# A change to a kernel

A Trainium2 kernel in raw Bass. Each change is traced through the code before it is run; then its result is given, and at the end why.

## The inputs

From the reference program:

~~~python
D_MODEL = 1024
BATCH = 1
SEQ = 512
DEPTH = 2
CTX_LEN = 256
GRID_W = 64
N_EVEN = (DEPTH + 1) // 2
N_ODD = DEPTH // 2
EPS = 1e-6
D_FOURIER = D_MODEL // 2
N_FOURIER_GROUPS = 4
FOURIER_GROUP_DIM = D_FOURIER // N_FOURIER_GROUPS
D_HYENA = D_MODEL // 2
HYENA_EMB_DIM = 33
HYENA_BANDS = (HYENA_EMB_DIM - 1) // 2
HYENA_FILTER_WIDTH = 64
HYENA_TARGET = 1e-2
HYENA_FAST_DECAY_PCT = 0.3
HYENA_SLOW_DECAY_PCT = 1.5
HYENA_MIN_DECAY = math.log(HYENA_TARGET) / HYENA_FAST_DECAY_PCT
HYENA_MAX_DECAY = math.log(HYENA_TARGET) / HYENA_SLOW_DECAY_PCT
MLA_HEADS = 16
Q_LORA_RANK = 256
KV_LORA_RANK = 128
QK_NOPE_DIM = 64
QK_ROPE_DIM = 32
V_HEAD_DIM = 64
QK_HEAD_DIM = QK_NOPE_DIM + QK_ROPE_DIM
ROPE_THETA = 10000.0
Q_BLOCK = 128
D_FF = 2816
N_MEM = 256
DA_HEADS = 4
DA_HEAD_DIM = 64
DA_V_DIM = 2 * DA_HEAD_DIM
DA_WIDTH = DA_HEADS * DA_V_DIM
HG_HEADS = 4
HG_DK = 128
HG_DV = 128
HG_WIDTH = HG_HEADS * HG_DV
HG_CHUNK = 64
HG_MIN_FORGET = 1e-20
MX_HEADS = 4
CONV_W = 3
def setup_inputs(seed=0):
    out = dict(first_inputs(seed))
    for name, value in second_inputs(seed + 1).items():
        if name != "x":
            out[name + "_2"] = value
    return out
def setup_inputs(seed=0):
    import zlib
    import numpy as np
    out = dict(_drawn_inputs(seed))
    spreads = {}
    factors = {'ctx': 3.252,
     'norm1': 7.996,
     'norm2': 33.733,
     'b_mod': 3.244,
     'ffn_conv_b': 64.0,
     'hy_conv_b': 8.0,
     'hy_filt_b1': 8.0,
     'hy_filt_b2': 8.0,
     'hy_filt_b3': 8.0,
     'hy_freq': 8.0,
     'mla_q_a_norm': 63.108,
     'mla_kv_a_norm': 64.0,
     'mla_q_norm': 58.258,
     'mla_k_norm': 64.0,
     'da_lambda_2': 3.129,
     'da_norm_g_2': 33.149,
     'hg_lb_fwd_2': 8.0,
     'hg_lb_bwd_2': 8.0,
     'hg_norm_g_2': 29.293,
     'conv_b_2': 6.651,
     'mem_2': 4.727,
     'w_mem_kv_2': 4.661}
    for name, (base, spread) in spreads.items():
        noise = np.random.default_rng([zlib.crc32(name.encode()), seed]).standard_normal(out[name].shape)
        drawn = base * np.exp(spread * noise) if base else spread * noise
        out[name] = __import__('jax').numpy.asarray(drawn.astype(out[name].dtype))
    for name, factor in factors.items():
        out[name] = (out[name] * factor).astype(out[name].dtype)
    return out
~~~

## The kernel

This version passes the check below. Parts that the changes do not touch are left out, as marked.

~~~python
import math
from contextlib import ExitStack
from functools import partial
import numpy as np
import concourse.bass as bass
from concourse import mybir
ALU = mybir.AluOpType
ACT = mybir.ActivationFunctionType
AX = mybir.AxisListType.X
F32 = mybir.dt.float32
F32R = mybir.dt.float32r
I32 = mybir.dt.int32
U8 = mybir.dt.uint8
D = 1024
S = 512
SC = 256
DFF = 2816
FT = DFF // 128
EPS = 1e-6
# ... lines 20 to 22 left out
SPLITS = 3
SLOT = 1024
NT = 8
ARENA = 27200
PCOLS = {}
# ... lines 28 to 34 left out
    PCOLS[_n] = _at
    _at += _w
NP = _at
ROWS = {"mla_q_norm": 0, "mla_k_norm": 96, "da_norm_g_2": 192, "hg_norm_g_2": 448, "da_lambda_2": 704}
# ... lines 39 to 43 left out
    def up(self, *key):
        self.n += 1
        if key:
            assert Steps.counted or key not in self.value, key
            self.value[key] = self.n
        return self.sem, 1
    def at(self, *key):
        if not Steps.counted:
            return self.sem, self.value.get(key, 0)
        return self.sem, self.value[key]
    def now(self):
        return self.sem, self.n
    def mark(self, *key):
        self.value[key] = self.n
# ... lines 58 to 73 left out
    def take(self, *key):
        b = next(x for x in self.turn if x not in self.kept)
        self.turn.remove(b)
        self.turn.append(b)
        self.former[key], self.holder[b] = self.holder[b], key
        self.place[key] = b
        return b
    def emptied(self, key, steps, *name):
        up = steps.up(*name)
        self.empty[key] = (steps.sem, steps.n)
        return up
    def free(self, *key):
        before = self.former[key]
        if before is None:
            return None, 0
        return self.empty[before] if Steps.counted else (None, 0)
# ... lines 90 to 97 left out
    def wait_ge(self, sem, value):
        if value > self.met.get(id(sem), 0):
            self.met[id(sem)] = value
            self.e.wait_ge(sem, value)
# ... lines 102 to 111 left out
        self.reciprocal, self.memset, self.copy_predicated = e.reciprocal, e.memset, e.copy_predicated
# ... lines 113 to 116 left out
        self.copy, self.activation, self.mul = e.copy, e.activation, e.mul
# ... lines 118 to 128 left out
    def raw(self, src, n, parts=128):
        if self.n == len(self.order):
            self.order.append((src, parts, n))
        self.n += 1
        return self.n - 1
# ... lines 134 to 138 left out
    def next(self):
        self.p += 1
        self.ask(self.p + SPLITS)
        return self.p - 1
    def here(self, name):
        at = self.beside.setdefault(self.n, [])
        if name not in at:
            at.append(name)
    def ap(self, r):
        src, parts, n = self.order[r]
        return self.tile[0:parts, r % SLOTS, 0:n]
    def landed(self, r):
        return self.sems[r % SLOTS], 16 * (r // SLOTS + 1)
    def frees(self, r, steps, *name):
        up = steps.up(*name)
        self.freed[r] = (steps.sem, steps.n)
        return up
# ... lines 156 to 159 left out
        self.key, self.units = key, units
        self.last, self.kt = units[-1][0], units[-1][2]
class Linear:
    def __init__(self, ring, name):
        self.ring, self.name, self.groups = ring, name, []
    def group(self, key, srcs):
        units = []
        for src, n, k0, k1 in srcs:
            units.append((len(self.ring.splits), k0, k1))
            self.ring.splits.append((src, n))
        self.groups.append(Group(key, units))
        return self
    def rows(self, src, n0, n1, kt, per=8, k0=0, kind="n"):
        for n in range(n0, n1):
            self.group((kind, n) if kind != "n" else n,
                       [(src[n][:, (k0 + a) * 128:(k0 + min(a + per, kt)) * 128], (min(a + per, kt) - a) * 128,
                         a, min(a + per, kt)) for a in range(0, kt, per)])
        return self
def last_of(gen):
    for _ in gen:
        pass
def program(nc, dr, out):
    ctx = ExitStack()
    with ctx:
        def sb(name, shape, dt=F32):
            return ctx.enter_context(nc.sbuf_tensor(name, shape, dt))
        def sem(name):
            return ctx.enter_context(nc.semaphore(name))
        X = sb("X", [128, 8, S])
        CX = sb("CX", [128, 8, SC])
        ringt = sb("ring", [128, SLOTS, SLOT])
        pv = sb("pv", [128, NP])
# ... lines 192 to 198 stand in the diff
        masks = sb("masks", [128, 5 * 128], U8)
        T = sb("T", [128, NT, 512])
        WH = sb("WH", [128, SPLITS, SLOT], F32R)
        WL = sb("WL", [128, SPLITS, SLOT], F32R)
# ... lines 203 to 206 left out
        HX = nc.alloc_sbuf_tensor_at("HX", [128, 8, 2, S], F32R, offset=base + 4 * 12288)
        HC = nc.alloc_sbuf_tensor_at("HC", [128, 8, 2, SC], F32R, offset=base + 4 * 20480)
        PS = [ctx.enter_context(nc.psum_tensor(f"ps{i}", [128, 512], F32)) for i in range(8)]
        bank = Banks()
        ring = Ring(ringt, [sem(f"ring{i}_landed") for i in range(SLOTS)])
# ... lines 212 to 215 left out
        split, mod, nm, lin, filt, four = (works[x] for x in ("split", "mod", "norm", "lin", "filt", "four"))
        hy, fw, mla, att, trn, da, mem, hg, st0 = (works[x] for x in ("hyena", "ffn", "mla", "att", "turn", "da", "mem",
                                                                     "hgrn", "start"))
# ... lines 219 to 221 left out
        def ps(*key):
            return PS[bank.place[key]]
        def col(name, i, parts=128):
            return pv[0:parts, PCOLS[name] + i:PCOLS[name] + i + 1]
        def buf(off, *dims):
            n = 1
            for d in dims:
                n *= d
            assert off + n <= ARENA, (off, n)
            a = AR[:, off:off + n]
            if len(dims) == 2:
                a = a.rearrange("p (a b) -> p a b", a=dims[0])
            elif len(dims) == 3:
                a = a.rearrange("p (a b c) -> p a b c", a=dims[0], b=dims[1])
            return a
# ... lines 237 to 240 left out
        halves = (hx, hc)
# ... lines 242 to 244 left out
        def ffn_plan(name, wname, dname, i, nst):
# ... lines 246 to 250 left out
            for p in range(len(sizes)):
# ... lines 252 to 254 left out
                L.rows(down, 0, 8, sizes[p], per=6, k0=L.bounds[p], kind=p)
                L.down_last.append(L.groups[-1].last)
            return L
# ... lines 258 to 264 stand in the diff
        for l_ in range(2):
            t_ = Linear(ring, f"tok{l_}")
# ... lines 267 to 321 left out
        def linear_pe(pe, L, ins, beside=None, groups=None, front=0):
# ... lines 323 to 351 left out
        def token_pe(pe, L, g, ready, beside=None):
            bs = [bank.take(L.name, g.key, t) for t in range(4)]
            for p, k0, k1 in g.units:
                assert ring.next() == p
                pe.wait_ge(*split.g.at("low", p))
                for k in range(k0, k1):
# ... lines 358 to 362 left out
                    for t in range(4):
                        tt = slice(t * 128, t * 128 + 128)
                        if k == 0:
                            pe.wait_ge(*bank.free(L.name, g.key, t))
                        pe.matmul(PS[bs[t]][:, :], xh[:, tt], high, k == 0, False)
                        pe.matmul(PS[bs[t]][:, :], xh[:, tt], low, False, False)
                        m = pe.matmul(PS[bs[t]][:, :], xl[:, tt], high, False, k == 7)
# ... lines 370 to 398 stand in the diff
                yield
# ... lines 400 to 427 stand in the diff
                d = sm[:, 80 + 8 * s:88 + 8 * s]
# ... lines 429 to 449 stand in the diff
                    act.wait_ge(*nm.v.at("first", name, k - 4 if k > 4 else 1))
                act.activation(T[:, 2 + k % 4 if k else r, 0:N], src(k), ACT.Square).then_inc(*nm.a.up("square", name, k))
        def first_sums_v(dve, name, N, r):
            dve.wait_ge(*nm.a.at("square", name, 0))
# ... lines 454 to 463 left out
        def total_pe(pe, name, acc, N, last, done, bname="sum"):
# ... lines 465 to 478 left out
                pool.tensor_copy(T[:, acc, 0:N], src).then_inc(*nm.g.up("add", name, k))
            else:
                pool.wait_ge(*nm.g.at("add", name, k - 1))
                pool.tensor_tensor(T[:, acc, 0:N], T[:, acc, 0:N], src, ALU.add).then_inc(*nm.g.up("add", name, k))
        def root_v(dve, name, N, DD, r, eps):
            dve.wait_ge(*nm.pe.at("total", name))
            dve.tensor_scalar(T[:, r, 0:N], ps("sum", name)[:, 0:N], 1.0 / DD, eps, ALU.mult,
                              ALU.add).then_inc(*bank.emptied(("sum", name), nm.v, "ms", name))
        def root_a(act, name, N, r):
            act.wait_ge(*nm.v.at("ms", name))
            act.activation(T[:, r, 0:N], T[:, r, 0:N], ACT.Sqrt).then_inc(*nm.a.up("root", name))
        def inverse_v(dve, name, N, r):
            dve.wait_ge(*nm.a.at("root", name))
            dve.reciprocal(T[:, r, 0:N], T[:, r, 0:N]).then_inc(*nm.v.up("inverse", name))
# ... lines 493 to 495 left out
        def mod_streams(name, i, part, gains):
            res = []
            for s in range(2):
                res.append(Stream(name + "xc"[s], lambda k, s=s: xs[s][:, k, :], (S, SC)[s],
                                  lambda k, s=s: sm[:, 80 + 8 * s + k:81 + 8 * s + k],
                                  lambda k, s=s: mods[i][:, part * 8 + k, s:s + 1], halves[s], r=s))
            return res
# ... lines 503 to 508 left out
        def parts_v(dve, name, sts, inplace=False):
# ... lines 510 to 534 left out
        def parts_a(act, name, sts, inplace=False):
# ... lines 536 to 550 left out
        def parts_g(pool, name, sts):
            for j, (k, s) in enumerate(part_items(sts)):
                if in_pool(sts, k, s, False):
                    hi, lo = sts[s].parts(k)
                    pool.wait_ge(*nm.a.at("high", name, j))
                    pool.tensor_tensor(lo, part_d(sts, j, k, s, False), hi,
                                       ALU.subtract).then_inc(*nm.g.up("low", name, j))
        def parts_done(name, sts, s, inplace=False):
            return lambda k: [(nm.g if in_pool(sts, k, s, inplace) else nm.v).at("low", name, k * len(sts) + s)]
        def roots_v(dve, sts):
            for q in sts:
# ... lines 562 to 573 stand in the diff
            if n >= 2:
                act.wait_ge(*nm.g.at("add", q.name + "2", n - 2))
            act.activation(T[:, 4 + n % 2, :], X[:, n, :], ACT.Square).then_inc(*nm.a.up("square", q.name, n))
# ... lines 577 to 584 left out
            mean = ps("mean", q.name)[:, :]
# ... lines 586 to 590 left out
            dve.scalar_tensor_tensor(T[:, 0, :], ps("sum", q.name + "2")[:, :], 1.0 / D, T[:, 2, :], ALU.mult,
                                     ALU.subtract).then_inc(*bank.emptied(("sum", q.name + "2"), nm.v))
            dve.wait_ge(*nm.v.now())
            dve.tensor_scalar(T[:, 0, :], T[:, 0, :], 0.0, LN_EPS, ALU.max, ALU.add).then_inc(*nm.v.up("ms", q.name))
# ... lines 595 to 597 left out
            act.mul(T[:, 1, :], ps("mean", q.name)[:, :], 1.0 / D).then_inc(*nm.a.up("mean", q.name))
# ... lines 599 to 971 left out
            eng.tensor_tensor(a, a, b, ALU.add).then_inc(*steps.up("half", i))
# ... lines 973 to 1015 left out
        def idft_a(act, s):
            L = LEN[s][0]
            act.wait_ge(*hy.v.at("rn"))
            for c in range(4):
                act.wait_ge(*hy.pe.at("idft", s, c))
                act.wait_ge(*hy.pe.at("dft", 1 + s, 3, 0))
                act.activation(last_tile(s, c).rearrange("p (t e) -> p e t", e=2),
                               ps("idft", s, c)[:, 0:L].rearrange("p (e t) -> p e t", e=2), ACT.Identity,
                               scale=rn[:, s, c:c + 1]).then_inc(*bank.emptied(("idft", s, c), hy.a, "last", s, c))
        def idft_v(dve, s):
            for c in range(4):
                t = last_tile(s, c)
                dve.wait_ge(*hy.a.at("last", s, c))
                dve.scalar_tensor_tensor(t, fbuf(O_VV, c, s), col("hy_bias", c), t, ALU.mult, ALU.add).then_inc(*hy.v.up())
                dve.wait_ge(*hy.v.now())
                dve.tensor_tensor(fbuf(O_X0, c, s), t, fbuf(O_X0, c, s), ALU.mult).then_inc(*hy.v.up("out", s, c))
        TILES = ((0, 0), (0, 1), (0, 2), (0, 3), (1, 0), (1, 1))
        def mixer_pe(pe, side):
# ... lines 1034 to 1040 stand in the diff
            next(side)
# ... lines 1042 to 1046 left out
            for i in range(3):
# ... lines 1048 to 1051 left out
                dft_pe(pe, i, 1, r)
# ... lines 1053 to 1059 stand in the diff
            for s in range(2):
                for kt in range(0, LEN[s][1], 2):
                    dve.wait_ge(*hy.pe.at("ut", s, kt))
# ... lines 1063 to 1069 stand in the diff
            next(side)
# ... lines 1071 to 1075 left out
            for i in range(3):
                dft_v(dve, i, 0)
                if i < 2:
                    next(side)
# ... lines 1080 to 1088 stand in the diff
            for s in range(2):
                for kt in range(1, LEN[s][1], 2):
# ... lines 1091 to 1097 stand in the diff
            next(side)
# ... lines 1099 to 1108 left out
            high_a(act, 1, range(4))
# ... lines 1110 to 1116 stand in the diff
            for s, kt in TILES:
# ... lines 1118 to 1132 left out
        def out_ready(s):
            return lambda k: [(trn.g if k < 4 else trn.v).at("low", k, s)]
# ... lines 1135 to 1140 stand in the diff
                    high_a(act, s, [k])
# ... lines 1142 to 1150 left out
                    dve.tensor_tensor(lo, y_of(k, s), hi, ALU.subtract).then_inc(*trn.v.up("low", k, s))
# ... lines 1152 to 1158 left out
                    pool.tensor_tensor(lo, y_of(k, s), hi, ALU.subtract).then_inc(*trn.g.up("low", k, s))
# ... lines 1160 to 1277 left out
        aq = buf(0, 2, 512)
        ckv = buf(1024, 768)
        kpe = buf(1792, 6, 32)
        qtok = buf(1984, 4, 384)
        ktok = buf(3520, 6, 384)
# ... lines 1283 to 1285 left out
        KT = [buf(9408, 4, 768), buf(16192, 4, 768)]
        VT = [buf(5824, 6, 256), CX[:, :, :].rearrange("p a b -> p (a b)")[:, 0:1536].rearrange("p (a b) -> p a b", a=6)]
        O1 = buf(20480, 4, 1024)
        Pb = buf(24576, 2, 768)
        scr = buf(26112, 768)
# ... lines 1291 to 1368 stand in the diff
            if extra != 1.0:
                dve.wait_ge(*W.v.now())
                dve.tensor_scalar(stat[:, 0:n], stat[:, 0:n], extra, None, ALU.mult).then_inc(*W.v.up())
            dve.wait_ge(*W.v.now())
            dve.tensor_tensor(x3, x3, stat[:, 0:n].unsqueeze(2).to_broadcast([128, n, w]), ALU.mult).then_inc(*W.v.up())
            dve.wait_ge(*W.v.now())
            dve.tensor_tensor(x3, x3, gain_row.unsqueeze(1).to_broadcast([128, n, w]), ALU.mult).then_inc(
                *W.v.up("normed", *name))
# ... lines 1377 to 1397 left out
        def turns(h):
            return [(qtok, range(4), lambda g: QT[g][0:96, h, :]),
# ... lines 1400 to 1406 stand in the diff
                b = bank.take("q", n, t)
                pe.wait_ge(*bank.free("q", n, t))
# ... lines 1409 to 1446 left out
        def heads_a(act, n):
            for t in range(4):
                act.wait_ge(*mla.pe.at("q", n, t))
                if n:
                    act.wait_ge(*mla.pe.at("turn", n - 1, 3, 2))
                act.copy(qtok[:, t, :], ps("q", n, t)[:, 0:384]).then_inc(*bank.emptied(("q", n, t), mla.a))
            yield
# ... lines 1454 to 1465 stand in the diff
                yield
                yield
                if x in (1, 4):
                    yield
            for h in range(4):
                heads_evict(act, act.copy, mla.a, n, h, 1)
                yield
            mla.a.mark("made", n)
        def heads_v(dve, n):
            yield
            dve.wait_ge(*mla.v.at("kpe"))
            for t in range(6):
                if n:
                    dve.wait_ge(*mla.pe.at("turn", n - 1, 3, 2))
                dve.tensor_copy(ktok[:, t, :].rearrange("p (h c) -> p h c", h=4)[:, :, 64:96],
                                kpe[:, t, :].unsqueeze(1).to_broadcast([128, 4, 32])).then_inc(*mla.v.up())
            yield
            q3 = qtok.rearrange("p t (h c) -> p (t h) c", h=4)
# ... lines 1484 to 1497 stand in the diff
# ... lines 1498 to 1584 left out
        def heads_attention(n):
            g = n % 2
            return Attention(n, lambda i: QT[g][0:96, i // 4, (i % 4) * 128:(i % 4) * 128 + 128],
                             lambda i: [KT[g][0:96, i // 4, 0:512], KT[g][0:96, i // 4, 512:768]],
                             lambda i, j: VT[g][:, j, (i // 4) * 64:(i // 4) * 64 + 64], SCALE,
                             lambda i: O1[:, i % 4, (4 * n + i // 4) * 64:(4 * n + i // 4) * 64 + 64], 64, Pb, PT,
# ... lines 1591 to 1598 stand in the diff
                for t in range(18):
                    for stage in range(3):
# ... lines 1601 to 1610 stand in the diff
                    scores_pe(pe, A, i)
                elif stage == 1:
# ... lines 1613 to 1619 stand in the diff
                    exp_v(dve, A, i)
                elif stage == 1:
# ... lines 1622 to 1635 stand in the diff
                pe.wait_ge(*bank.free("o", k))
                pe.wait_ge(*att.v.at("out", 3, 15))
                for t in range(4):
                    m = pe.transpose(PS[b][:, t * 128:t * 128 + 128], O1[:, t, k * 128:k * 128 + 128], ident[:, :])
# ... lines 1640 to 1645 stand in the diff
                act.copy(hx(k)[0], ps("o", k)[:, :]).then_inc(*trn.a.up("o", k))
# ... lines 1647 to 1872 left out
        def da_norm_v(dve, l):
            lam_init = 0.8 - 0.6 * math.exp(-0.3 * l)
            g0 = ROWS["da_norm_g_2"] + 128 * l
# ... lines 1876 to 1882 stand in the diff
                head_norm_a(act, da, ("d", l, h), 4, sm[:, 176:180])
# ... lines 1884 to 1889 left out
        rst = buf(26624, 512)
# ... lines 1891 to 2139 left out
        def recurrence(equal, level, far, out, finish):
# ... lines 2141 to 2154 left out
            for e in ends:
                last_of(e)
        def finish_v(dve, l, h):
# ... lines 2158 to 2164 stand in the diff
        def finish_a(act, l, h):
# ... lines 2166 to 2217 left out
        def tensor(pe):
# ... lines 2219 to 2227 left out
            last_of(side)
# ... lines 2229 to 2240 stand in the diff
            mla_out_pe(pe)
            sts = mod_streams("n3", 1, 3, "norm2")[0:1]
# ... lines 2243 to 2245 left out
            for l in range(2):
                ready = parts_done(ins_of[l].name, [ins_of[l]], 0, True)
# ... lines 2248 to 2260 left out
                ln_pe(pe, ln_2[l], lin.v.at("res", L_ffb[l].name, L_ffb[l].groups[-1].key, 0))
# ... lines 2262 to 2268 stand in the diff
            sts = mod_streams("n0", 0, 0, "norm1")
# ... lines 2270 to 2273 left out
            scales_v(dve, 0, "norm1", 1)
            parts_v(dve, "n0", sts)
# ... lines 2276 to 2294 stand in the diff
                tok_v(dve, l)
# ... lines 2296 to 2312 left out
        def scalar(act):
# ... lines 2314 to 2330 left out
            last_of(side)
            parts_a(act, "n0", sts)
# ... lines 2333 to 2348 stand in the diff
# ... lines 2349 to 2394 left out
        def sync(sp):
# ... lines 2396 to 2400 left out
            for r in range(len(ring.order) + 1):
                for name in ring.beside.get(r, ()):
                    if name == "inputs":
                        sp.dma_start(rows[:, :], dr["rows"]).then_inc(*lds["rows"])
                        sp.dma_start(sm[:, 64:68].bitcast(I32), dr["pos"]).then_inc(*lds["pos"])
                        sp.dma_start(sm[:, 68:76], dr["invf2"]).then_inc(*lds["invf"])
# ... lines 2407 to 2413 stand in the diff
                        sp.dma_start(CX[:, :, :], dr["memT"]).then_inc(*lds["mem0"])
                    else:
                        sp.wait_ge(*hg.pe.at("out", 0, 3))
                        sp.wait_ge(*hg.v.at("mix", 0, 3))
                        sp.dma_start(CX[:, :, :], dr["memT"]).then_inc(*lds["mem1"])
                if r < len(ring.order):
                    src, parts, n = ring.order[r]
# ... lines 2421 to 2470 left out
        tt = pos / np.float32(L - 1)
# ... lines 2472 to 2514 left out
        K, N = w.shape[-2:]
# ... lines 2516 to 2519 left out
        K, N = w.shape[-2:]
# ... lines 2521 to 2532 left out
    arr["rows"] = _np.tile(_np.concatenate([a[n].reshape(-1) for n in ROWS])[None, :], (128, 1))
# ... lines 2534 to 2551 left out
    arr["mla_w_a"] = tiled(a["mla_w_in"][0][:, :384])
    arr["mla_w_kpe"] = tiled(a["mla_w_in"][0][:, 384:416], 32)[0]
# ... lines 2554 to 2566 left out
    arrays, dr = {}, {}
# ... lines 2568 to 2570 left out
        dr[name] = nc.dram_tensor(f"in_{name}", v.shape, _mybir.dt.from_np(v.dtype), kind="ExternalInput").ap()
# ... lines 2572 to 2576 left out
~~~

## The check

Each version is built for the chip and then run in the instruction-level simulator with its race detector on. The run must end, and the outputs must be finite and agree with the reference within bounds. A version can fail by a data race, a semaphore race, a deadlock, NaN or inf, wrong values, a read of memory that it has not written, or a refusal by the build. The simulator fills memory that was never written with NaN and refuses most reads of bytes that still belong to an earlier tile.

## Change 1, to the kernel above

~~~diff
--- before.py
+++ after.py
@@ -192,7 +192,7 @@
         rows = sb("rows", [128, NROW])
         mods = [sb("mod0", [128, 48, 2]), sb("mod1", [128, 48, 2])]
         cs = sb("cs", [128, 8, 32])
-        pick = sb("pick", [128, 2])
+        pick = sb("pick", [128, 32])
         sm = sb("sm", [128, 256])
         ident = sb("ident", [128, 128])
         ones = sb("ones", [128, 128])
@@ -258,7 +258,7 @@
         L_in = Linear(ring, "fh_in").rows(dr["fh_w_in"], 0, 16, 8)
         L_out = Linear(ring, "fh_out").rows(dr["fh_w_out"], 0, 8, 8)
         L_ffn0 = ffn_plan("ffn0", "ffn_w_up", "ffn_w_down", 0, 2)
-        L_a = Linear(ring, "mla_a").rows(dr["mla_w_a"], 0, 3, 8).group("kpe", [(dr["mla_w_kpe"], 256, 0, 8)])
+        L_a = Linear(ring, "mla_a").rows(dr["mla_w_a"], 0, 3, 8)
         L_o = Linear(ring, "mla_o").rows(dr["mla_w_o"], 0, 8, 8)
         L_ffn1 = ffn_plan("ffn1", "ffn_w_up", "ffn_w_down", 1, 1)
         L_tok, L_mq, L_hg, L_hv, L_mix, L_ffb = [], [], [], [], [], []
@@ -370,29 +370,50 @@
                 m.then_inc(*split.pe.up("used", p))
                 if beside is not None:
                     next(beside, None)
+        PLACE = {c: i for i, c in enumerate((*range(0, 10), 12, 13, 14, 15, 10, 11, *range(16, 24)))}
+        def row_of(c):
+            return T[:, 6 + PLACE[c] % 2, :]
+        def rows_pe(pe, c):
+            b = bank.take("mod", c)
+            pe.wait_ge(*bank.free("mod", c))
+            for q in range(4):
+                r = ring.raw(dr["w_mod"][c // 12][c % 12][q], 1024)
+                pe.wait_ge(*ring.landed(r))
+                for j in range(2):
+                    k = 2 * q + j
+                    o = PS[b][32 * (k % 4):32 * (k % 4) + 32, :]
+                    m = pe.matmul(o, cs[:, k, :], ring.ap(r)[:, j * 512:j * 512 + 512], k < 4, k >= 4)
+                m.then_inc(*ring.frees(r, mod.pe, "row", c, q))
+        def turned_pe(pe, c, b, at):
+            pe.wait_ge(*mod.a.at("row", c))
+            for j in range(4):
+                o = PS[b][:, at + 2 * j:at + 2 * j + 2]
+                m = pe.matmul(o, row_of(c)[:, j * 128:j * 128 + 128], pick[:, 0:2], True, True)
+            m.then_inc(*mod.pe.up("turned", c))
+        def row_a(act, c):
+            act.wait_ge(*mod.pe.at("row", c, 3))
+            i = PLACE[c]
+            if i >= 2:
+                act.wait_ge(*mod.pe.at("turned", next(x for x in PLACE if PLACE[x] == i - 2)))
+            act.copy(row_of(c), ps("mod", c)[:, :]).then_inc(*bank.emptied(("mod", c), mod.a, "row", c))
+        def added_v(dve, key, c, n):
+            i, f = c // 12, c % 12
+            at = PCOLS["b_mod"] + 48 * i + 4 * f
+            dve.wait_ge(*mod.pe.at("turned", c + n - 1))
+            dve.tensor_tensor(mods[i][:, 4 * f:4 * f + 4 * n, :],
+                              ps(*key)[:, 0:8 * n].rearrange("p (a b) -> p a b", b=2),
+                              pv[:, at:at + 4 * n].unsqueeze(2).to_broadcast([128, 4 * n, 2]),
+                              ALU.add).then_inc(*bank.emptied(key, mod.v, "added", c))
         def adaln_pe(pe, chunks):
             def turned(c):
-                pe.wait_ge(*mod.a.at("row", c))
                 b = bank.take("mod_t", c)
                 pe.wait_ge(*bank.free("mod_t", c))
-                for j in range(4):
-                    m = pe.matmul(PS[b][:, 2 * j:2 * j + 2], T[:, 6 + c % 2, j * 128:j * 128 + 128], pick[:, :], True,
-                                  True)
-                m.then_inc(*mod.pe.up("turned", c))
+                turned_pe(pe, c, b, 0)
             before = None
             pe.wait_ge(*mod.a.at("cond"))
             pe.wait_ge(*mod.v.at("pick"))
             for c in chunks:
-                b = bank.take("mod", c)
-                pe.wait_ge(*bank.free("mod", c))
-                for q in range(4):
-                    r = ring.raw(dr["w_mod"][c // 12][c % 12][q], 1024)
-                    pe.wait_ge(*ring.landed(r))
-                    for j in range(2):
-                        k = 2 * q + j
-                        o = PS[b][32 * (k % 4):32 * (k % 4) + 32, :]
-                        m = pe.matmul(o, cs[:, k, :], ring.ap(r)[:, j * 512:j * 512 + 512], k < 4, k >= 4)
-                    m.then_inc(*ring.frees(r, mod.pe, "row", c, q))
+                rows_pe(pe, c)
                 if before is not None:
                     turned(before)
                 before = c
@@ -400,28 +421,31 @@
             turned(before)
         def adaln_a(act, chunks):
             for c in chunks:
-                act.wait_ge(*mod.pe.at("row", c, 3))
-                if c >= 2:
-                    act.wait_ge(*mod.pe.at("turned", c - 2))
-                act.copy(T[:, 6 + c % 2, :], ps("mod", c)[:, :]).then_inc(
-                    *bank.emptied(("mod", c), mod.a, "row", c))
+                row_a(act, c)
                 yield
         def adaln_v(dve, chunks):
-            def added(c):
-                i, f = c // 12, c % 12
-                at = PCOLS["b_mod"] + 48 * i + 4 * f
-                dve.wait_ge(*mod.pe.at("turned", c))
-                dve.tensor_tensor(mods[i][:, 4 * f:4 * f + 4, :],
-                                  ps("mod_t", c)[:, 0:8].rearrange("p (a b) -> p a b", a=4),
-                                  pv[:, at:at + 4].unsqueeze(2).to_broadcast([128, 4, 2]),
-                                  ALU.add).then_inc(*bank.emptied(("mod_t", c), mod.v, "added", c))
             before = None
             for c in chunks:
                 if before is not None:
-                    added(before)
+                    added_v(dve, ("mod_t", before), before, 1)
                 before = c
                 yield
-            added(before)
+            added_v(dve, ("mod_t", before), before, 1)
+        def some_pe(pe, c0, n):
+            b = bank.take("mod_n", c0)
+            pe.wait_ge(*bank.free("mod_n", c0))
+            for c in range(c0, c0 + n):
+                rows_pe(pe, c)
+                if c > c0:
+                    turned_pe(pe, c - 1, b, 8 * (c - 1 - c0))
+            turned_pe(pe, c, b, 8 * (c - c0))
+        def some_a(act, c0, n, waits=()):
+            for done in waits:
+                act.wait_ge(*done)
+            for c in range(c0, c0 + n):
+                row_a(act, c)
+        def some_v(dve, c0, n):
+            added_v(dve, ("mod_n", c0), c0, n)
         def scales_v(dve, i, name, part):
             dve.wait_ge(*mod.v.now())
             for s in range(2):
@@ -429,21 +453,6 @@
                 dve.scalar_tensor_tensor(d, mods[i][:, part * 8:part * 8 + 8, s], 1.0,
                                          pv[:, PCOLS[name] + 8 * i:PCOLS[name] + 8 * i + 8],
                                          ALU.add, ALU.mult).then_inc(*nm.v.up())
-        def squares_a(act, name, src, N, KT, waits=()):
-            for k in range(KT):
-                for done in waits:
-                    act.wait_ge(*done)
-                if k >= 4:
-                    act.wait_ge(*nm.pe.at("sum", name, k - 4))
-                act.activation(T[:, 2 + k % 4, 0:N], src(k), ACT.Square).then_inc(*nm.a.up("square", name, k))
-        def squares_pe(pe, name, N, KT):
-            b = bank.take("sum", name)
-            pe.wait_ge(*bank.free("sum", name))
-            for k in range(KT):
-                pe.wait_ge(*nm.a.at("square", name, k))
-                pe.matmul(PS[b][:, 0:N], ones[:, :], T[:, 2 + k % 4, 0:N], k == 0,
-                          k == KT - 1).then_inc(*nm.pe.up("sum", name, k))
-            nm.pe.mark("total", name)
         def first_sums_a(act, name, src, N, r):
             for k in range(8):
                 if k >= 4:
@@ -562,12 +571,14 @@
                 root_v(dve, q.name, q.N, D, q.r, EPS)
             for q in sts:
                 inverse_v(dve, q.name, q.N, q.r)
-        def norm_v(dve, name, sts):
+        def norm_v(dve, name, sts, c0, n):
             roots_v(dve, sts)
             parts_v(dve, name, sts)
-        def norm_a(act, name, sts):
+            some_v(dve, c0, n)
+        def norm_a(act, name, sts, c0, n):
             for q in sts:
                 root_a(act, q.name, q.N, q.r)
+            some_a(act, c0, n, [nm.pe.at("total", q.name) for q in sts])
             parts_a(act, name, sts)
         def ln_sums_a(act, q, n, done):
             act.wait_ge(*done)
@@ -1034,7 +1045,6 @@
             for s in range(2):
                 turn_u_pe(pe, s)
             next(side)
-            next(side)
             tb = tables_pe(pe)
             for s, kt in TILES:
                 tile_pe(pe, tb, s, kt)
@@ -1053,7 +1063,6 @@
                 next(side)
             idft_pe(pe, 0)
             next(side)
-            next(side, None)
             idft_pe(pe, 1)
             last_of(side)
         def mixer_v(dve, side):
@@ -1063,7 +1072,6 @@
                     dve.tensor_copy(ut[s][:, kt, :], ps("ut", s, kt)[:, :]).then_inc(
                         *bank.emptied(("ut", s, kt), hy.v, "ut", s, kt))
                 hy.v.mark("ut", s)
-            next(side)
             next(side)
             for s, kt in TILES:
                 tile_v(dve, s, kt)
@@ -1080,9 +1088,8 @@
                 dft_v(dve, i, 1)
                 product_v(dve, i)
                 next(side)
+            idft_v(dve, 0)
             next(side)
-            idft_v(dve, 0)
-            next(side, None)
             idft_v(dve, 1)
             last_of(side)
         def mixer_a(act, side):
@@ -1091,7 +1098,6 @@
                     act.wait_ge(*hy.pe.at("ut", s, kt))
                     act.copy(ut[s][:, kt, :], ps("ut", s, kt)[:, :]).then_inc(*bank.emptied(("ut", s, kt), hy.a))
                 hy.a.mark("ut", s)
-            next(side)
             next(side)
             for s, kt in TILES:
                 tile_a(act, s, kt)
@@ -1110,7 +1116,6 @@
             idft_a(act, 0)
             next(side)
             high_a(act, 0, range(4))
-            next(side, None)
             idft_a(act, 1)
             last_of(side)
         def mixer_g(pool):
@@ -1135,6 +1140,7 @@
         def out_pe(pe):
             linear_pe(pe, L_out, lambda g: [(halves[s], (S, SC)[s], out_ready(s)) for s in range(2)], front=2)
             totals_pe(pe, ["n1x", "n1c"])
+            some_pe(pe, 10, 2)
         def out_a(act):
             for k in range(4, 8):
                 for s in range(2):
@@ -1291,78 +1297,87 @@
         st = sm[:, 224:256]
         st2 = sm[:, 160:184]
         SCALE = 96 ** -0.5
-        SMALL = (("qa", 2, 512, 256, 0), ("kv", 1, 512, 128, 1), ("kvc", 1, 256, 128, 0))
-        def small_src(name):
-            if name == "qa":
-                return lambda k: aq[:, k, :]
-            return lambda k: ckv[:, 0:512] if name == "kv" else ckv[:, 512:768]
+        sq, KP = buf(7360, 4, 512), buf(9408, 768)
+        epsq, rkv = sm[:, 200:204], sm[:, 204:210]
         def low_rank_pe(pe):
             sts = mod_streams("n2", 1, 0, "norm1")
             def ready(s):
                 return parts_done("n2", sts, s)
-            linear_pe(pe, L_a, lambda g: [(halves[s], (S, SC)[s], ready(s)) for s in range(1 + (g.key == 2))],
-                      groups=L_a.groups[0:3], front=2)
-            g = L_a.groups[3]
-            p = ring.next()
-            pe.wait_ge(*split.g.at("low", p))
-            b = bank.take("kpe")
-            pe.wait_ge(*bank.free("kpe"))
+            linear_pe(pe, L_a, lambda g: [(halves[s], (S, SC)[s], ready(s)) for s in range(1 + (g.key == 2))], front=2)
+            r = ring.raw(dr["mla_w_kpe"], 256)
+            pe.wait_ge(*ring.landed(r))
+            bs = [bank.take("kpe", i) for i in range(2)]
+            for i, (N, parts) in enumerate(((S, HX), (SC, HC))):
+                pe.wait_ge(*bank.free("kpe", i))
+                for half in range(2):
+                    for x in range(2):
+                        for j in range(4):
+                            k = 4 * half + j
+                            m = pe.matmul(PS[bs[i]][32 * j:32 * j + 32, 0:N], ring.ap(r)[:, k * 32:k * 32 + 32], parts[:, k, x, :].bitcast(F32),
+                                          half == 0 and x == 0, half == 1 and x == 1)
+            m.then_inc(*ring.frees(r, mla.pe, "kpe rows"))
+            b = bank.take("stat")
+            pe.wait_ge(*bank.free("stat"))
+            pe.wait_ge(*mla.a.at("low"))
+            for t in range(4):
+                for k in range(2):
+                    pe.matmul(PS[b][:, t:t + 1], sq[:, k, t * 128:t * 128 + 128], ones[:, 0:1], k == 0, k == 1)
             for t in range(6):
-                for k in range(8):
-                    src = (HX, HC)[t // 4]
-                    tt = slice((t % 4) * 128, (t % 4) * 128 + 128)
-                    c = slice(k * 32, k * 32 + 32)
-                    o = PS[b][:, t * 32:t * 32 + 32]
-                    pe.matmul(o, src[:, k, 0, tt], WH[:, p % SPLITS, c], k == 0, False)
-                    pe.matmul(o, src[:, k, 0, tt], WL[:, p % SPLITS, c], False, False)
-                    m = pe.matmul(o, src[:, k, 1, tt], WH[:, p % SPLITS, c], False, k == 7)
-            m.then_inc(*split.pe.up("used", p))
-            for name, KT_, N, DD, r in SMALL:
-                squares_pe(pe, name, N, KT_)
+                m = pe.matmul(PS[b][:, 4 + t:5 + t], sq[:, 2 + t // 4, t % 4 * 128:t % 4 * 128 + 128], ones[:, 0:1], True, True)
+            m.then_inc(*mla.pe.up("stat"))
+            b = bank.take("kpe_t")
+            pe.wait_ge(*bank.free("kpe_t"))
+            pe.wait_ge(*mla.a.at("kpe"))
+            for t in range(6):
+                m = pe.matmul(PS[b][:, t * 32:t * 32 + 32], KP[:, t * 128:t * 128 + 128], pick[:, :], True, True)
+            m.then_inc(*mla.pe.up("kpe"))
         def low_rank_a(act):
             for g in L_a.groups:
                 cast_to(act, g.last + 2)
-                if g.key == "kpe":
-                    continue
                 act.wait_ge(*split.pe.at("used", g.last))
+                gain = col("mla_q_a_norm", g.key) if g.key < 2 else col("mla_kv_a_norm", 0)
                 for s in range(1 + (g.key == 2)):
+                    N = (S, SC)[s]
+                    o = ps(L_a.name, g.key, s)[:, 0:N]
                     dst = aq[:, g.key, :] if g.key < 2 else ckv[:, 0:512] if s == 0 else ckv[:, 512:768]
-                    act.copy(dst, ps(L_a.name, g.key, s)[:, 0:(S, SC)[s]]).then_inc(
-                        *bank.emptied((L_a.name, g.key, s), mla.a))
+                    act.activation(sq[:, g.key + s, 0:N], o, ACT.Square).then_inc(*mla.a.up())
+                    act.activation(dst, o, ACT.Identity, scale=gain).then_inc(*bank.emptied((L_a.name, g.key, s), mla.a))
+                mla.a.mark("low")
+            act.wait_ge(*mla.pe.at("kpe rows"))
+            for i, N in enumerate((S, SC)):
+                act.copy(KP[:, i * S:i * S + N], ps("kpe", i)[:, 0:N]).then_inc(*bank.emptied(("kpe", i), mla.a))
+            mla.a.mark("kpe")
             cast_to(act, g.last + 3)
-            act.wait_ge(*mla.a.now())
-            before = ()
-            for name, KT_, N, DD, r in SMALL:
-                squares_a(act, name, small_src(name), N, KT_, before)
-                before = [nm.pe.at("sum", name, KT_ - 1)]
-            for name, KT_, N, DD, r in SMALL:
-                root_a(act, name, N, r)
+            act.wait_ge(*mla.v.at("mean kv"))
+            act.activation(rkv, rkv, ACT.Sqrt).then_inc(*mla.a.up("root kv"))
         def low_rank_v(dve):
-            dve.wait_ge(*split.pe.at("used", L_a.groups[3].last))
-            dve.tensor_copy(kpe, ps("kpe")[:, 0:192].rearrange("p (a b) -> p a b", a=6)).then_inc(
-                *bank.emptied(("kpe",), mla.v, "kpe"))
-            for name, KT_, N, DD, r in SMALL:
-                src = small_src(name)
-                root_v(dve, name, N, DD, r, EPS)
-                inverse_v(dve, name, N, r)
-                dve.wait_ge(*nm.v.now())
-                for k in range(KT_):
-                    gain = col("mla_q_a_norm", k) if name == "qa" else col("mla_kv_a_norm", 0)
-                    dve.scalar_tensor_tensor(src(k), src(k), gain, T[:, r, 0:N], ALU.mult, ALU.mult).then_inc(*nm.v.up())
-            nm.v.mark("small")
+            dve.wait_ge(*mla.pe.at("stat"))
+            dve.tensor_scalar(rkv, ps("stat")[:, 4:10], 1.0 / 128, EPS, ALU.mult, ALU.add).then_inc(*mla.v.up("mean kv"))
+            dve.tensor_scalar(epsq, ps("stat")[:, 0:4], EPS / 256, EPS * EPS, ALU.mult, ALU.add).then_inc(
+                *bank.emptied(("stat",), mla.v))
+            dve.wait_ge(*mla.pe.at("kpe"))
+            dve.tensor_copy(kpe, ps("kpe_t")[:, 0:192].rearrange("p (a b) -> p a b", a=6)).then_inc(
+                *bank.emptied(("kpe_t",), mla.v, "kpe"))
+            dve.wait_ge(*mla.a.at("root kv"))
+            dve.reciprocal(rkv, rkv).then_inc(*mla.v.up("small"))
         def low_rank_g(pool):
             for g in L_a.groups:
                 rest_to(pool, g.last + 2)
             rest_to(pool, g.last + 3)
-        def head_norm_v(dve, W, name, x3, n, w, gain_row, scratch, stat, eps, extra=1.0):
+        def head_norm_v(dve, W, name, x3, n, w, gain_row, scratch, stat, extra=1.0, eps_of=None):
             s3 = scratch[:, 0:n * w].rearrange("p (a b) -> p a b", a=n)
             dve.wait_ge(*W.v.now())
             dve.tensor_tensor(s3, x3, x3, ALU.mult).then_inc(*W.v.up())
             dve.wait_ge(*W.v.now())
             dve.tensor_reduce(stat[:, 0:n], s3, AX, ALU.add).then_inc(*W.v.up())
             dve.wait_ge(*W.v.now())
-            dve.tensor_scalar(stat[:, 0:n], stat[:, 0:n], 1.0 / w, eps, ALU.mult, ALU.add).then_inc(
-                *W.v.up("ms", *name))
+            if eps_of is None:
+                dve.tensor_scalar(stat[:, 0:n], stat[:, 0:n], 1.0 / w, EPS, ALU.mult, ALU.add).then_inc(
+                    *W.v.up("ms", *name))
+            else:
+                by_tile = stat[:, 0:n].rearrange("p (t h) -> p t h", h=4)
+                dve.scalar_tensor_tensor(by_tile, by_tile, 1.0 / w, eps_of, ALU.mult, ALU.add).then_inc(
+                    *W.v.up("ms", *name))
             yield
             dve.wait_ge(*W.a.at("root", *name))
             dve.reciprocal(stat[:, 0:n], stat[:, 0:n]).then_inc(*W.v.up())
@@ -1400,7 +1415,7 @@
                     (ktok, range(4), lambda g: KT[g][0:96, h, 0:512]),
                     (ktok, range(4, 6), lambda g: KT[g][0:96, h, 512:768])]
         def heads_pe(pe, n):
-            pe.wait_ge(*nm.v.at("small"))
+            pe.wait_ge(*mla.a.at("low"))
             r = ring.raw(dr["mla_w_uq"][n], 768)
             pe.wait_ge(*ring.landed(r))
             for t in range(4):
@@ -1454,12 +1469,13 @@
             for t in range(6):
                 act.wait_ge(*mla.pe.at("kv", n, t))
                 kv = ps("kv", n, t)[:, :].rearrange("p (h c) -> p h c", h=4)
-                act.copy(ktok[:, t, :].rearrange("p (h c) -> p h c", h=4)[:, :, 0:64], kv[:, :, 0:64]).then_inc(
-                    *mla.a.up())
+                act.wait_ge(*mla.v.at("small"))
+                act.activation(ktok[:, t, :].rearrange("p (h c) -> p h c", h=4)[:, :, 0:64], kv[:, :, 0:64], ACT.Identity,
+                               scale=rkv[:, t:t + 1]).then_inc(*mla.a.up())
                 if n >= 2:
                     act.wait_ge(*att.pe.at("values", n - 2, 15))
-                act.copy(VT[n % 2][:, t, :].rearrange("p (h c) -> p h c", h=4), kv[:, :, 64:128]).then_inc(
-                    *bank.emptied(("kv", n, t), mla.a, "kv", n, t))
+                act.activation(VT[n % 2][:, t, :].rearrange("p (h c) -> p h c", h=4), kv[:, :, 64:128], ACT.Identity,
+                               scale=rkv[:, t:t + 1]).then_inc(*bank.emptied(("kv", n, t), mla.a, "kv", n, t))
             yield
             for x in range(5):
                 head_norm_a(act, mla, (n, x), 8, st2)
@@ -1484,14 +1500,14 @@
             k3 = ktok.rearrange("p t (h c) -> p (t h) c", h=4)
             dve.wait_ge(*mla.a.at("kv", n, 5))
             for j in range(2):
-                yield from head_norm_v(dve, mla, (n, j), q3[:, 8 * j:8 * j + 8, :], 8, 96, rows[:, 0:96], scr, st2, EPS)
+                yield from head_norm_v(dve, mla, (n, j), q3[:, 8 * j:8 * j + 8, :], 8, 96, rows[:, 0:96], scr, st2,
+                                       eps_of=epsq[:, 2 * j:2 * j + 2].unsqueeze(2).to_broadcast([128, 2, 4]))
                 yield
             dve.wait_ge(*lds["rope"])
             rope_v(dve, qtok.rearrange("p t (h c) -> p t h c", h=4))
             yield
             for j in range(3):
-                yield from head_norm_v(dve, mla, (n, 2 + j), k3[:, 8 * j:8 * j + 8, :], 8, 96, rows[:, 96:192], scr, st2,
-                                       EPS)
+                yield from head_norm_v(dve, mla, (n, 2 + j), k3[:, 8 * j:8 * j + 8, :], 8, 96, rows[:, 96:192], scr, st2)
                 yield
             rope_v(dve, ktok[:, 0:4, :].rearrange("p t (h c) -> p t h c", h=4))
             mla.v.mark("heads", n)
@@ -1591,8 +1607,9 @@
                              [mla.v.at("made", n), mla.a.at("made", n)])
         def latent(run, heads, last_mod):
             for x, _ in enumerate(heads(0)):
-                if x % 4 == 2:
+                if x % 3 == 2:
                     next(last_mod, None)
+            last_of(last_mod)
             for n in range(4):
                 beside = heads(n + 1) if n < 3 else iter(())
                 A = heads_attention(n)
@@ -1601,10 +1618,7 @@
                         if 0 <= t - stage < 16:
                             run(stage, A, t - stage)
                     next(beside, None)
-                    if t % 4 == 2:
-                        next(last_mod, None)
                 last_of(beside)
-            last_of(last_mod)
         def latent_pe(pe):
             def run(stage, A, i):
                 if stage == 0:
@@ -1613,7 +1627,7 @@
                     turn_pe(pe, A, i)
                 else:
                     values_pe(pe, A, i)
-            latent(run, lambda n: heads_pe(pe, n), adaln_pe(pe, range(16, 24)))
+            latent(run, lambda n: heads_pe(pe, n), adaln_pe(pe, range(18, 22)))
         def latent_v(dve):
             def run(stage, A, i):
                 if stage == 0:
@@ -1622,14 +1636,14 @@
                     turn_v(dve, A, i)
                 else:
                     values_v(dve, A, i)
-            latent(run, lambda n: heads_v(dve, n), adaln_v(dve, range(16, 24)))
+            latent(run, lambda n: heads_v(dve, n), adaln_v(dve, range(18, 22)))
         def latent_a(act):
             def run(stage, A, i):
                 if stage == 0:
                     exp_a(act, A, i)
                 elif stage == 1:
                     turn_a(act, A, i)
-            latent(run, lambda n: heads_a(act, n), adaln_a(act, range(16, 24)))
+            latent(run, lambda n: heads_a(act, n), adaln_a(act, range(18, 22)))
         def mla_out_pe(pe):
             for k in range(8):
                 b = bank.take("o", k)
@@ -1640,6 +1654,7 @@
                 m.then_inc(*trn.pe.up("o", k))
             linear_pe(pe, L_o, lambda g: [(hx, S, lambda k: [trn.v.at("o", k)])])
             totals_pe(pe, ["n3x"])
+            some_pe(pe, 22, 2)
         def mla_out_a(act):
             for k in range(8):
                 act.wait_ge(*trn.pe.at("o", k))
@@ -1876,7 +1891,7 @@
             dve.wait_ge(*da.a.at("out", l, 15))
             for h in range(4):
                 yield from head_norm_v(dve, da, ("d", l, h), MIXD[:, :, h * 128:h * 128 + 128], 4, 128,
-                                       rows[:, g0:g0 + 128], buf(6144, 512), sm[:, 176:180], EPS, extra=1.0 - lam_init)
+                                       rows[:, g0:g0 + 128], buf(6144, 512), sm[:, 176:180], extra=1.0 - lam_init)
                 yield
         def da_norm_a(act, l):
             for h in range(4):
@@ -2158,7 +2173,7 @@
             g0 = ROWS["hg_norm_g_2"] + 128 * l
             x3 = MIXH[:, :, h * 128:h * 128 + 128]
             dve.wait_ge(*hg.a.at("out", l, h))
-            yield from head_norm_v(dve, hg, ("h", l, h), x3, 4, 128, rows[:, g0:g0 + 128], rst, sm[:, 176:180], EPS)
+            yield from head_norm_v(dve, hg, ("h", l, h), x3, 4, 128, rows[:, g0:g0 + 128], rst, sm[:, 176:180])
             yield
             dve.wait_ge(*hg.v.now())
             dve.tensor_tensor(x3, x3, gt[:, :, h * 128:h * 128 + 128], ALU.mult).then_inc(*hg.v.up("mix", l, h))
@@ -2229,12 +2244,13 @@
             ring.ask(SPLITS)
             ring.here("inputs")
             in_pe(pe, filter_pe(pe))
-            side = adaln_pe(pe, range(4, 16))
+            side = adaln_pe(pe, (*range(4, 10), *range(12, 16)))
             mixer_pe(pe, side)
             out_pe(pe)
             sts = mod_streams("n1", 0, 3, "norm2")
             ffn_pe(pe, L_ffn0, lambda s: parts_done("n1", sts, s))
             totals_pe(pe, ["n2x", "n2c"])
+            some_pe(pe, 16, 2)
             low_rank_pe(pe)
             ring.here("rope")
             latent_pe(pe)
@@ -2262,7 +2278,7 @@
         def vector(dve):
             dve.wait_ge(*lds["pv"])
             dve.wait_ge(*lds["ident"])
-            dve.tensor_reduce(pick[:, :], ident[:, :].rearrange("p (g s) -> p s g", g=4)[:, 0:2, :], AX,
+            dve.tensor_reduce(pick[:, :], ident[:, :].rearrange("p (g s) -> p s g", g=4), AX,
                               ALU.add).then_inc(*mod.v.up("pick"))
             dve.wait_ge(*lds["masks"])
             dve.tensor_copy(masks[:, :], buf(20480, 640).bitcast(I32)).then_inc(*st0.v.up("masks"))
@@ -2276,19 +2292,19 @@
             in_v(dve, filter_v(dve))
             lin.v.mark("in end")
             dve.wait_ge(*filt.a.at("sine", "sin"))
-            side = adaln_v(dve, range(4, 16))
+            side = adaln_v(dve, (*range(4, 10), *range(12, 16)))
             mixer_v(dve, side)
             out_v(dve)
             scales_v(dve, 0, "norm2", 4)
-            norm_v(dve, "n1", mod_streams("n1", 0, 3, "norm2"))
+            norm_v(dve, "n1", mod_streams("n1", 0, 3, "norm2"), 10, 2)
             ffn1_v(dve, L_ffn0)
             scales_v(dve, 1, "norm1", 1)
-            norm_v(dve, "n2", mod_streams("n2", 1, 0, "norm1"))
+            norm_v(dve, "n2", mod_streams("n2", 1, 0, "norm1"), 16, 2)
             low_rank_v(dve)
             latent_v(dve)
             mla_out_v(dve)
             scales_v(dve, 1, "norm2", 4)
-            norm_v(dve, "n3", mod_streams("n3", 1, 3, "norm2")[0:1])
+            norm_v(dve, "n3", mod_streams("n3", 1, 3, "norm2")[0:1], 22, 2)
             ffn1_v(dve, L_ffn1)
             ln_v(dve, ln_in)
             for l in range(2):
@@ -2333,16 +2349,16 @@
             cast_to(act, SPLITS - 1)
             in_a(act, filter_a(act))
             lin.a.mark("in end")
-            side = adaln_a(act, range(4, 16))
+            side = adaln_a(act, (*range(4, 10), *range(12, 16)))
             mixer_a(act, side)
             out_a(act)
-            norm_a(act, "n1", mod_streams("n1", 0, 3, "norm2"))
+            norm_a(act, "n1", mod_streams("n1", 0, 3, "norm2"), 10, 2)
             ffn1_a(act, L_ffn0, ["n2x", "n2c"])
-            norm_a(act, "n2", mod_streams("n2", 1, 0, "norm1"))
+            norm_a(act, "n2", mod_streams("n2", 1, 0, "norm1"), 16, 2)
             low_rank_a(act)
             latent_a(act)
             mla_out_a(act)
-            norm_a(act, "n3", mod_streams("n3", 1, 3, "norm2")[0:1])
+            norm_a(act, "n3", mod_streams("n3", 1, 3, "norm2")[0:1], 22, 2)
             last_ffn_a(act, L_ffn1, ln_in, lambda j, n: col("ffn_conv_w", 66 + 22 * j + n),
                        lambda n: col("ffn_conv_b", 22 + n), False)
             ln_a(act, ln_in)
@@ -2407,7 +2423,7 @@
                         sp.dma_start(zin[0:33, :], dr["zT"]).then_inc(*lds["z"])
                         sp.dma_start(wf[0:64, :], dr["filt_w"]).then_inc(*lds["fw"])
                     elif name == "rope":
-                        sp.wait_ge(*nm.v.at("small"))
+                        sp.wait_ge(*mla.v.at("small"))
                         sp.dma_start(tabs, dr["rope1f"].rearrange("p (a b) -> p a b", a=4)).then_inc(*lds["rope"])
                     elif name == "mem0":
                         sp.wait_ge(*lin.v.at("res", "ffn1", (1, 7), 0))
~~~

### Trace

1. Hunks in order.
- `pick` widens from [128, 2] to [128, 32]; `L_a` loses its `kpe` group.
- The adaLN helpers split into `rows_pe`, `turned_pe`, `row_a`, `added_v`. `PLACE` chooses T[6] or T[7]. New `some_pe/a/v`; `some_pe` and `some_v` use bank key `mod_n`. `squares_a` and `squares_pe` go.
- `norm_v` and `norm_a` gain two chunks each.
- The mixer drops two `next(side)` per engine and moves one DVE call.
- `out_pe`, `tensor` and `mla_out_pe` gain `some_pe` for 10, 16 and 22.
- `low_rank_*` is rewritten: `sq`, `KP`, `epsq`, `rkv`, banks `kpe` 0/1, `stat`, `kpe_t`.
- `head_norm_v` drops `eps` and gains `eps_of`. `heads_*` scale by `rkv`.
- `latent` runs chunks 18..21 during heads(0). The chunk ranges and the rope wait change.

2. `pick`. The reduce reads `p (g s) -> p s g` with g=4, giving [128,32,4] to [128,32]: pick[p,s] is 1 where p%32 == s. `turned_pe` uses `pick[:, 0:2]`, the same two columns as before. Growth is 120 bytes per partition.

3. Chunk order. `PLACE` gives 0..9 places 0..9, 12..15 places 10..13, 10 and 11 places 14 and 15, and 16..23 themselves. Issue order is mixer 4..9, 12..15; out 10, 11; after ffn0 16, 17; latent 18..21; mla_out 22, 23. This is the order of `PLACE` once the start has done 0..3. `row_a(10)` has i=14 and waits `turned` of place 12, chunk 14, whose row sat in T[6], the slot now rewritten. `row_a(11)` waits chunk 15. `row_a(16)` waits chunk 10.

4. Are the modulation columns ready when used? Part p of a block is chunks 2p and 2p+1. norm2 of block 0 needs parts 3 and 4, chunks 6..9, finished in the mixer. norm1 of block 1 needs 12..15, also finished there. norm2 of block 1 needs 18..21, finished by `last_of(last_mod)`. Gate parts are 4/5, 10/11, 16/17 and 22/23, each added before the phase it gates. `scales_v` waits `mod.v.now()`.

5. The gate adds of `some_v` come after that `scales_v` wait. Is a DVE read of the gate then ordered? The add increments `mod.v` through `bank.emptied(key, mod.v, ...)`. The next PE user of that bank must wait it by `bank.free`. An ffn takes far more than eight banks before its down outputs, whose PE counts DVE waits for. The consuming lines are left out, but the chain orders the add through PE.

6. `some_pe(10, 2)`: bank b holds `mod_n`; chunk 10 writes columns 0..7, chunk 11 columns 8..15. Each matmul has both flags True, so first_mm clears bits only, and the Trainium skill's PSUM page says data stays. `added_v` waits `turned` 11, then reads 16 columns as [128,8,2] against 8 bias columns. Shapes agree.

7. T[6], T[7] against the norm sums. `some_a` waits `total` for every stream before the first `row_a`, so PE has read the accumulators, wherever `acc` lies. Whether `part_d` also uses those tiles stands in left-out lines, so no finding rests on it.

8. Ring during `some_pe`: 8 raw loads follow up to three splits asked ahead. If the out phase left the last one uncast, its slot would block the raws while ACT waits in `some_a`. The ends of `out_a`, `mla_out_a` and the ffn are left out; `low_rank_a` does end with `cast_to(act, g.last + 3)`. This stays a risk.

9. Mixer counts. DVE's visible mandatory calls were 2, 1, then 2+3 in the loop, then 1: 9, plus one with a default. Now they are 8, while chunks fall from 12 to 10. With two further calls in the hidden lines, 10 matches 10 exactly, as 11 plus the default matched 12. The hidden lines decide, and that count fits the old default. DVE's moved call now follows `idft_v(dve, 0)`, like PE's.

10. `kpe` rows. For quadrant j, k is j then 4+j, x is 0 and 1: four matmuls into PS[32j:32j+32], first_mm at half 0, x 0. The zero region is bank times quadrant, so the four groups are independent. Operands are both fp32: `ring.ap(r)[:, k*32:...]` is [128,32], `parts[:, k, x, :].bitcast(F32)` is [128,512] or [128,256]. `linear_pe` has already waited for the parts of both streams (group 2 takes s=1). `KP` times `pick` sums the four quadrants and turns the tile: [128 tokens, 32].

11. `stat`. `sq` slots are 0, 1 (qa), 2 (kv), 3 (kvc), from `g.key + s`. Columns 0..3 accumulate k=0,1; columns 4..9 take slot `2 + t // 4`, so t=5 reads slot 3 at 128..255, inside the 256 written. Groups close before the next opens. The final `low` mark covers every ACT write.

12. Arena: `sq` is 7360..9407, `KP` 9408..10175, below HX at 12288 and clear of `VT[0]` (5824..7359). `KP` overlays KT[0]; its eviction follows later PE work, and PE completes in order after the `kpe_t` reads.

13. Algebra. Scaling q by r and normalising with EPS equals normalising q with EPS/r², that is EPS·(sum/256) + EPS², which is `epsq`. `q3[8j:8j+8]` is tiles 2j and 2j+1, and `eps_of` takes the same columns. K and V are scaled by `rkv[:, t:t+1]`, token tile t. Gains stay per partition.

14. Waits in the rewrite: DVE `mean kv`, ACT Sqrt, DVE `root kv`, reciprocal `small`. ACT waits `small` before reading `rkv`. `epsq` precedes `mla.v.now()` in `head_norm_v`. ACT's `kpe rows` wait needs only PE, whose raw load comes after splits up to last+3; no cycle with two or more slots. The rope DMA waits `mla.v` `small`, which follows PE's last HX read.

15. `latent`: heads(0) on ACT has 18 stages, so calls fall at 2, 5, 8, 11, 14. PE at 5 needs ACT's row from 2, an earlier stage. Closed for the visible stages.

16. Weighing: no printed line fails. A slot deadlock in step 8 ranks first among risks, then T[6]/T[7] in step 7, then the hidden call count. The riskiest new access is `row_a` over the sums' tiles, closed against the totals by `act.wait_ge(*done)`. The forecast is a pass.

Verdict before the run: it passes the check (chance of passing: 70 in 100).

### Result

The version passed the check. It also gave the right result on a Trainium2 chip.

## Why change 1 passed

A near version read memory that it had not written, or went out of bounds:

~~~text
RuntimeError: Attempt to read data for sbuf tensor AR_49 (id: 23) accessed memory that's potentially conflicting with
  - HX_51 (line 207, 
~~~

From that version to this one:

~~~diff
--- before.py
+++ after.py
@@ -1308,5 +1308,5 @@
             pe.wait_ge(*ring.landed(r))
             bs = [bank.take("kpe", i) for i in range(2)]
-            for i, (N, parts) in enumerate(((S, buf(12288, 8, 2, 512)), (SC, buf(20480, 8, 2, 256)))):
+            for i, (N, parts) in enumerate(((S, HX), (SC, HC))):
                 pe.wait_ge(*bank.free("kpe", i))
                 for half in range(2):
@@ -1314,5 +1314,5 @@
                         for j in range(4):
                             k = 4 * half + j
-                            m = pe.matmul(PS[bs[i]][32 * j:32 * j + 32, 0:N], ring.ap(r)[:, k * 32:k * 32 + 32], parts[:, k, x, :],
+                            m = pe.matmul(PS[bs[i]][32 * j:32 * j + 32, 0:N], ring.ap(r)[:, k * 32:k * 32 + 32], parts[:, k, x, :].bitcast(F32),
                                           half == 0 and x == 0, half == 1 and x == 1)
             m.then_inc(*ring.frees(r, mla.pe, "kpe rows"))
~~~

The easiest place to break is the new `kpe` product, which rereads the split parts of the normed stream as plain fp32. Those bytes have two names: `HX` is laid out with `nc.alloc_sbuf_tensor_at("HX", ..., offset=base + 4 * 12288)`, and the arena view starting at 12288 floats reaches the same place.

The near version read them through the arena, as `buf(12288, 8, 2, 512)` and `buf(20480, 8, 2, 256)`. Its message says that a read of `AR_49` touched memory potentially conflicting with `HX_51`. It is cut off after that, so the exact pair of accesses is only likely: the `kpe` matmul's read against the split parts stored under `HX`. The passing version loops over `((S, HX), (SC, HC))` and reads `parts[:, k, x, :].bitcast(F32)`. The read then belongs to the tensor that owns the bytes, and the bitcast alone changes the F32R dtype to F32.

The rule comes from the message and from the stated check, which refuses most reads of bytes still belonging to an earlier tile. It follows the tensor that is named, so an equal address does not help. No chip result is given for the near version.

Four quadrant groups share each bank; the PSUM page makes the zero region bank times quadrant, so their `first_mm` flags do not clear one another.

The trace in hindsight. The forecast was right. Step 10 came nearest: it treated both operands as fp32 and quoted the bitcast, but never asked which tensor owns the bytes, the risk that the near run shows.

Step 15 is false: "calls fall at 2, 5, 8, 11, 14". Of its 18 stages, 0 to 17, stage 17 also has `x % 3 == 2`, so there are six calls; the extra one is harmless because of `next(last_mod, None)`. Step 8 is loose too: `low_rank_a` does not end with `cast_to(act, g.last + 3)`, since the `mean kv` wait and the Sqrt on `rkv` follow it.

Steps 7 and 8 rested on left-out lines, and step 9 on a guess of two hidden calls. The pass shows no failure from the sums' tiles, the ring or the call counts in this run; it does not confirm the guessed number of hidden calls.

To carry over. When a change rereads bytes that sit under both an arena and a tensor placed at an offset inside it, check that the read names the tensor that holds the data, with a bitcast for another dtype of the same size, and not an arena view of the same address.
